# A change to a kernel

A Trainium2 kernel in raw Bass. Each change is traced through the code before it is run; then its result is given, and at the end why.

## The inputs

From the reference program:

~~~python
D_MODEL = 1024
BATCH = 1
SEQ = 256
DEPTH = 2
GDN_HEADS = 4
GDN_DK = 64
GDN_DV = 64
GDN_QK_W = GDN_HEADS * GDN_DK
GDN_V_W = GDN_HEADS * GDN_DV
GDN_QKV_W = 2 * GDN_QK_W + GDN_V_W
GDN_CONV = 4
GDN_CHUNK = 64
S5_WIDTH = 256
S5_GROUP_CH = 16
S5_GROUPS = S5_WIDTH // S5_GROUP_CH
S5_STATE = 64
DIFF_HEADS = 4
DIFF_DQK = 64
DIFF_DV = 2 * DIFF_DQK
DIFF_QK_W = DIFF_HEADS * 2 * DIFF_DQK
DIFF_V_W = DIFF_HEADS * DIFF_DV
Q_BLOCK = 128
MIX_WIDTH = GDN_V_W + S5_WIDTH + DIFF_V_W
IN_SIZES = (GDN_QKV_W, GDN_V_W, GDN_HEADS, GDN_HEADS, S5_WIDTH, DIFF_QK_W, DIFF_QK_W, DIFF_V_W)
IN_WIDTH = sum(IN_SIZES)
PEER_HEADS = 8
PEER_DQ = 128
PEER_DHALF = PEER_DQ // 2
N_KEYS = 128
N_EXPERTS = N_KEYS * N_KEYS
PEER_TOPK = 16
PEER_BLOCK = 128
NORM_EPS = 1e-6
kernel_name = "hybrid_gdn_s5_diffattn_peer"
~~~

The reference program's inputs, by name, type and shape:

~~~text
x: float32 [1, 256, 1024]
norm1_g: float32 [2, 1024]
w_in: float32 [2, 1024, 2824]
gdn_conv_w: float32 [2, 4, 768]
gdn_a_log: float32 [2, 4]
gdn_dt_bias: float32 [2, 4]
gdn_norm_g: float32 [2, 64]
s5_lambda_re: float32 [2, 16, 64]
s5_lambda_im: float32 [2, 16, 64]
s5_b_re: float32 [2, 16, 64, 16]
s5_b_im: float32 [2, 16, 64, 16]
s5_c_re: float32 [2, 16, 16, 64]
s5_c_im: float32 [2, 16, 16, 64]
s5_d: float32 [2, 256]
s5_log_step: float32 [2, 16]
s5_glu_w: float32 [2, 256, 512]
s5_glu_b: float32 [2, 512]
diff_lq1: float32 [2, 64]
diff_lk1: float32 [2, 64]
diff_lq2: float32 [2, 64]
diff_lk2: float32 [2, 64]
diff_norm_g: float32 [2, 128]
w_out: float32 [2, 1024, 1024]
norm2_g: float32 [2, 1024]
peer_wq: float32 [2, 1024, 1024]
peer_keys: float32 [2, 8, 2, 128, 64]
peer_u: float32 [2, 16384, 1024]
peer_v: float32 [2, 16384, 1024]
final_g: float32 [1024]
~~~

## The kernel

This version passes the check below. Parts that the changes do not touch are left out, as marked.

~~~python
from contextlib import ExitStack
import numpy as np
import concourse.bass as bass
from concourse import mybir
P = 128
D = 1024
KT = D // P
SEQ = 256
TB = SEQ // P
DEPTH = 2
HEADS = 4
DK = 64
CONV = 4
QKV = 3 * HEADS * DK
CT = QKV // P
GROUPS, GCH, NSTATE = 16, 16, 64
ROUNDS = 3
MT = GROUPS * NSTATE // P
DV2 = 128
PH = 8
NKEY = 128
TOPK = 16
NEXP = NKEY * NKEY
EPS = 1e-6
BLK = 256
NEG = -1.0e30
LOWEST = -3.0e38
F32 = mybir.dt.float32
U32 = mybir.dt.uint32
ALU = mybir.AluOpType
ACT = mybir.ActivationFunctionType
AX = mybir.AxisListType.X
IN_COLS = {"u": 1032, "qkv0": 0, "qkv1": 256, "qkv2": 512, "z": 768,
           "v0": 2312, "v1": 2568, "q0": 1288, "q1": 1544, "k0": 1800, "k1": 2056}
BLOCKS = list(IN_COLS) + [f"out{i}" for i in range(4)] + [f"wq{i}" for i in range(4)]
NB = len(BLOCKS)
RING = 8
FIRST_SLOT = RING - NB % RING
def slot(n):
    return (n + FIRST_SLOT) % RING
FILLS = ["u", "qkv0", "qkv1", "qkv2", "ab", "z", "v0", "v1", "q0", "q1", "k0", "k1"]
def fields(*pairs):
    at, out = 0, {}
    for name, n in pairs:
        out[name] = (at, at + n)
        at += n
    return out, at
COLS, NCOLS = fields(("g1", KT), ("conv", CT * CONV), ("lre", MT), ("lim", MT), ("lst", MT), ("dsk", 2),
                     ("wab", KT * 8), ("bre", 2 * P), ("bim", 2 * P), ("cre", MT * 32), ("cim", MT * 32),
                     ("glu", 2 * 512))
ROWS, NROWS = fields(("alog", HEADS), ("dt", HEADS), ("gng", DK), ("lq1", 64), ("lk1", 64), ("lq2", 64),
                     ("lk2", 64), ("dng", DV2), ("glb", 512), ("g2", D), ("laminit", 1), ("lamrest", 1),
                     ("expoff", 1), ("pad", 1))
LEVELS = 7
CST, NCST = fields(("ident", P), ("tri", P), ("negT", P), ("negq", P), ("lev", LEVELS * P), ("iota", TOPK))
class Signal:
    def __init__(self, sem, per_layer, start=0):
        self.sem, self.per_layer, self.start = sem, per_layer, start
    def __call__(self, layer, k):
        return self.sem, layer * self.per_layer + (k + self.start)
def build(nc, x, w_blocks, cols_d, rows_d, keys_d, u_tab, v_tab, cst_d, fin_d, out):
    with ExitStack() as ctx:
        _build(nc, ctx, x, w_blocks, cols_d, rows_d, keys_d, u_tab, v_tab, cst_d, fin_d, out)
def _build(nc, ctx, x, w_blocks, cols_d, rows_d, keys_d, u_tab, v_tab, cst_d, fin_d, out):
    def sb(name, shape, dt=F32):
        return ctx.enter_context(nc.sbuf_tensor(name, shape, dt))
    def signal(name, per_layer, start=0):
        return Signal(ctx.enter_context(nc.semaphore(name)), per_layer, start)
    h = sb("h", [P, TB, D])
    hn = sb("hn", [P, TB, D])
    hnT = sb("hnT", [P, KT, SEQ])
# ... lines 72 to 78 left out
    def col(name):
        return cols[:, COLS[name][0]:COLS[name][1]]
    def row(name):
        return rows[:, ROWS[name][0]:ROWS[name][1]]
    def const(name):
        return cst[:, CST[name][0]:CST[name][1]]
# ... lines 85 to 87 left out
    wring = big[:, 0:16384].rearrange("p (s k c) -> p s k c", s=RING, k=KT)
# ... lines 89 to 91 left out
    def scratch(n):
        a = taken[0]
        taken[0] += n
        assert taken[0] <= 32768, taken[0]
        return big[:, a:a + n]
# ... lines 97 to 113 left out
    dec, LT, ML, TI, TIT, XM, QK = (
        [mats[c][i] for c in range(TB)] for i in range(7))
    keyT = [convd[:, 3 * c:3 * c + 3, :].rearrange("p k (g t) -> p k g t", g=2) for c in range(TB)]
    sreg = scores[:, :, :, :].rearrange("p b h n -> p (b h n)")
# ... lines 118 to 127 left out
    glu_t = uT
    kd = kb[:, 0, :]
    unew = zbuf
# ... lines 131 to 138 left out
    def tiny(n, dt=F32):
        a = sm[0]
        sm[0] += n
        assert sm[0] <= 1024
        return small[:, a:a + n] if dt == F32 else small[:, a:a + n].bitcast(dt)
# ... lines 144 to 157 left out
    dss = tiny(8)
# ... lines 159 to 172 left out
    MX = (0, 8, 12, 16)
    ps = ctx.enter_context(nc.psum_tensor("ps", [P, 8, 512], F32))
    def bank(i):
        return ps[:, i, :]
    cst_in = signal("cst_in", 0)
    x_in = signal("x_in", 0)
    params_in = signal("params_in", 3 * 16)
    slot_blocks = [len([n for n in range(NB) if slot(n) == s]) for s in range(RING)]
    w_in = [signal(f"w_in{s}", 16 * slot_blocks[s]) for s in range(RING)]
    w_used = signal("w_used", NB)
# ... lines 183 to 185 left out
    out_done = signal("out_done", 0)
    h_ready = signal("h_ready", 1, start=1)
    ss_ready = signal("ss_ready", 3)
    inv_ready = signal("inv_ready", 3)
    rstd_ready = signal("rstd_ready", 3)
    hn_ready = signal("hn_ready", 3)
    tr_done = signal("tr_done", 12)
    trT_ready = signal("trT_ready", 12)
    fill_done = signal("fill_done", len(FILLS))
    fill_act = signal("fill_act", len(FILLS))
    pads_ready = signal("pads_ready", 1)
    step_ready = signal("step_ready", 1)
    half_angle = signal("half_angle", 1)
    sines_ready = signal("sines_ready", 1)
# ... lines 200 to 235 left out
    vnew_done = signal("vnew_done", TB)
    vnew_ready = signal("vnew_ready", TB)
    kd_ready = signal("kd_ready", 1)
    state_done = signal("state_done", 1)
# ... lines 240 to 250 left out
    pd_ready = signal("pd_ready", ROUNDS)
    pT_done = signal("pT_done", ROUNDS)
    pT_ready = signal("pT_ready", ROUNDS)
    ao_done = signal("ao_done", TB)
    ao_inv = signal("ao_inv", 1)
    ao_root = signal("ao_root", 1)
    mix_ready = signal("mix_ready", 1)
    proj_done = signal("proj_done", 4)
    resid = signal("resid", 4)
    pq_done = signal("pq_done", 5)
    pq_ready = signal("pq_ready", 5)
    sc_done = signal("sc_done", 5)
    sc_ready = signal("sc_ready", 1 + PH)
    xy_ready = signal("xy_ready", 2)
    y_init = signal("y_init", 1)
    NG = PH * TB
# ... lines 267 to 282 left out
    def nat_tanh(j):
        return nat[:, :, :].rearrange("p b c -> p (b c)")[:, j * SEQ:(j + 1) * SEQ]
    @block.sync
    def _(sp):
        sp.dma_start(cst[:, :], cst_d).then_inc(cst_in.sem, 16)
        sp.dma_start(h[:, :, :], x.rearrange("o (b p) d -> p (o b) d", p=P)).then_inc(x_in.sem, 16)
        with sp.Fori(0, DEPTH) as layer:
# ... lines 290 to 294 left out
            for n in range(NB):
# ... lines 296 to 299 left out
                sp.dma_start(wring[:, slot(n), :, :].rearrange("p k c -> p (k c)"),
                             w_blocks[bass.ds(layer * NB + n, 1), :, :].rearrange("o p c -> p (o c)")
                             ).then_inc(w_in[slot(n)].sem, 16)
        sp.wait_ge(*params_free(DEPTH, 0))
        sp.dma_start(row("g2"), fin_d).then_inc(fin_in.sem, 16)
        sp.wait_ge(final_ready.sem, 1)
        sp.dma_start(out.rearrange("o (b p) d -> p (o b) d", p=P), hn[:, :, :]).then_inc(out_done.sem, 16)
        sp.wait_ge(out_done.sem, 16)
    @block.tensor
    def _(pe):
        def mm(o, a, b, start=True, stop=True):
            return nc.tensor.matmul(o, a, b, start=start, stop=stop, skip_group_check=True)
        def turn(o, a):
            return nc.tensor.transpose(o, a, ident)
        def turn_block(src, t):
            for b in range(2):
                for k in range(4):
                    ins = turn(bank(2 * t + b)[:, k * P:(k + 1) * P], src[:, t, (4 * b + k) * P:(4 * b + k + 1) * P])
                ins.then_inc(tr_done.sem, 1)
        def turn_tokens(src, banks):
            for b in range(4):
                for k in range(2):
                    for t in range(TB):
                        ins = turn(bank(banks[b])[:, (2 * k + t) * P:(2 * k + t + 1) * P],
                                   src[:, t, (2 * b + k) * P:(2 * b + k + 1) * P])
                ins.then_inc(tr_done.sem, 1)
        def block_in(layer, n):
            pe.wait_ge(*w_in[slot(n)](layer, 16 * (n // RING + 1)))
        def fill_wait(layer, f):
            prev = f - 4
            if prev >= 0:
                pe.wait_ge(*fill_act(layer, prev + 1))
        def fill(layer, f):
            name = FILLS[f]
            o = bank(4 + f % 4)
            fill_wait(layer, f)
            if name == "ab":
                for t in range(TB):
                    for k in range(KT):
                        ins = mm(o[:, 8 * t:8 * t + 8], hnT[:, k, t * P:(t + 1) * P],
                                 col("wab").rearrange("p (k c) -> p k c", k=KT)[:, k, :], k == 0, k == KT - 1)
                ins.then_inc(fill_done.sem, 1)
                return
            n = BLOCKS.index(name)
            w = wring[:, slot(n), :, :]
            block_in(layer, n)
            for j in range(2):
                for k in range(KT):
                    if name[0] in "zv":
                        ins = mm(o[:, j * 256:(j + 1) * 256], hnT[:, k, j * P:(j + 1) * P], w[:, k, :],
                                 k == 0, k == KT - 1)
                    else:
                        ins = mm(o[:, j * 256:(j + 1) * 256], w[:, k, j * P:(j + 1) * P], hnT[:, k, :],
                                 k == 0, k == KT - 1)
            ins.then_inc(fill_done.sem, 1)
            pe.wait_ge(*fill_done(layer, f + 1))
            pe.sem_inc(w_used.sem, 1)
        def bu(layer, m):
            if m >= 3:
                pe.wait_ge(*bu_used(layer, m - 2))
            r = slice(32 * (m % 4), 32 * (m % 4) + 32)
            for i, name in enumerate(("bre", "bim")):
                ins = mm(bank(m % 3)[:, 256 * i:256 * i + 256],
                         col(name).rearrange("p (c n) -> p c n", c=2)[r, m // 4, :], uT[r, m // 4, :])
            ins.then_inc(bu_done.sem, 1)
        def y_part(layer, m):
            pe.wait_ge(*state_ready(layer, m + 1))
            if m == 0:
                pe.wait_ge(*cz_ready(layer, 1))
            for i, cz in enumerate((cz_re, cz_im)):
                ins = mm(bank(3)[:, 256 * (m // 4):256 * (m // 4) + 256], cz[:, m, :], s5st[:, m % 2, i, :],
                         m % 4 == 0 and i == 0, m % 4 == 3 and i == 1)
            ins.then_inc(y_acc.sem, 1)
        pe.wait_ge(cst_in.sem, 16)
        pe.sem_inc(v_used.sem, TOPK)
        pe.sem_inc(params_free.sem, 1)
        with pe.Fori(0, DEPTH) as layer:
            pe.wait_ge(*hn_ready(layer, 1))
            turn_tokens(hn, (4, 5, 6, 7))
            pe.wait_ge(*params_in(layer, 48))
            pe.wait_ge(*trT_ready(layer, 4))
            fill(layer, 0)
            pe.wait_ge(*fill_act(layer, 1))
            for m in range(3):
                bu(layer, m)
            for f in range(1, len(FILLS)):
                fill(layer, f)
# ... lines 387 to 392 left out
            for c in range(TB):
                ins = mm(bank(0)[:, 4 * c:4 * c + 4], tri, gg[:, c, :])
            for c in range(TB):
                for hd in range(HEADS):
                    ins = mm(bank(1 + c)[:, hd * P:(hd + 1) * P], XM[c][:, hd, :], tri)
            ins.then_inc(gcum_done.sem, 1)
            pe.wait_ge(*fill_act(layer, len(FILLS)))
# ... lines 400 to 406 left out
            def glu(t):
                for k in range(2):
                    ins = mm(bank(3 + 4 * t), s5w[:, k, t * P:(t + 1) * P],
                             col("glu").rearrange("p (k n) -> p k n", k=2)[:, k, :], k == 0, k == 1)
                ins.then_inc(glu_done.sem, 1)
# ... lines 412 to 454 left out
            def att_turn(r):
                pe.wait_ge(*pd_ready(layer, r + 1))
                if r == 0:
                    pe.wait_ge(*att_max(layer, ROUNDS))
                elif r == 2:
                    pe.wait_ge(*pT_ready(layer, 1))
                for i in range(4):
                    src = (prob0[:, i, 0, :] if r == 0 else
                           prob1[:, 2 * (r - 1) + i // 2, 0, (i % 2) * P:(i % 2 + 1) * P])
                    ins = turn(bank(7 if r == 1 else 3)[:, i * P:(i + 1) * P], src)
                ins.then_inc(pT_done.sem, 1)
            def att_values(t):
                pe.wait_ge(*pT_ready(layer, 2 if t == 0 else 3))
                for hd in range(HEADS):
                    for kb_ in range(t + 1):
                        lhs = pT0[:, hd // 2, hd % 2, :] if t == 0 else pT1[:, hd, kb_, :]
                        ins = mm(bank(7 if t == 0 else 3)[:, hd * P:(hd + 1) * P], lhs,
                                 vbuf[:, kb_, hd * P:(hd + 1) * P], kb_ == 0, kb_ == t)
                ins.then_inc(ao_done.sem, 1)
            between = {1: [lambda: att_scores(0)], 2: [lambda: att_scores(1)], 3: [lambda: att_scores(2)],
                       4: [lambda: att_turn(0)], 5: [lambda: att_turn(1), lambda: att_turn(2)],
                       6: [lambda: att_values(0)]}
            for lv in range(1, LEVELS):
                for c in range(TB):
                    pe.wait_ge(*t_ready(layer, TB * (lv - 1) + c + 1))
                    for hd in range(HEADS):
                        ins = mm(bank(4 * c)[:, hd * P:(hd + 1) * P], ML[c][:, hd, :], TI[c][:, hd, :])
                    ins.then_inc(x_done.sem, 1)
                for c in range(TB):
                    pe.wait_ge(*x_ready(layer, TB * (lv - 1) + c + 1))
                    for hd in range(HEADS):
                        ins = mm(bank(4 * c + 1)[:, hd * P:(hd + 1) * P], XM[c][:, hd, :], TIT[c][:, hd, :])
                        if lv < LEVELS - 1:
                            ins = mm(bank(4 * c + 2)[:, hd * P:(hd + 1) * P], TIT[c][:, hd, :], XM[c][:, hd, :])
                    ins.then_inc(upd_done.sem, 1)
                for step in between[lv]:
                    step()
            def solve(c, rhs):
                for hd in range(HEADS):
                    ins = mm(bank(4 * c)[:, hd * DK:(hd + 1) * DK], TIT[c][:, hd, :], rhs[:, hd * DK:(hd + 1) * DK])
                ins.then_inc(vnew_done.sem, 1)
            def inside(c):
                for hd in range(HEADS):
                    ins = mm(bank(4 * c + 2)[:, hd * DK:(hd + 1) * DK], QK[c][:, hd, :],
                             unew[:, c, hd * DK:(hd + 1) * DK])
                ins.then_inc(gout_done.sem, 1)
            pe.wait_ge(*rhs_ready(layer, 1))
            pe.wait_ge(*t_ready(layer, TB * LEVELS))
            solve(0, nat[:, 0, 512:768])
            att_values(1)
            pe.wait_ge(*vnew_ready(layer, 1))
            pe.wait_ge(*kd_ready(layer, 1))
            for g in range(2):
                ins = mm(bank(1)[:, g * P:(g + 1) * P], kd[:, g * P:(g + 1) * P], unew[:, 0, g * P:(g + 1) * P])
            ins.then_inc(state_done.sem, 1)
            inside(0)
            pe.wait_ge(*sbd_ready(layer, 1))
            for i, kind in enumerate((2, 0)):
                for g in range(2):
                    ins = mm(bank(5)[:, 256 * i + g * P:256 * i + (g + 1) * P], keyT[1][:, kind, g, :],
                             XM[0][:, g, :])
            ins.then_inc(inter_done.sem, 1)
            pe.wait_ge(*rhs_ready(layer, 2))
            solve(1, nat[:, 1, 512:768])
            pe.wait_ge(*vnew_ready(layer, 2))
            inside(1)
            def project(t, half):
                for i in (2 * half, 2 * half + 1):
                    n = BLOCKS.index(f"out{i}")
                    if t == 0:
                        block_in(layer, n)
                    for k in range(KT):
                        ins = mm(bank(4 + 2 * t + half)[:, 256 * (i % 2):256 * (i % 2) + 256],
                                 hnT[:, k, t * P:(t + 1) * P], wring[:, slot(n), k, :], k == 0, k == KT - 1)
                ins.then_inc(proj_done.sem, 1)
            pe.wait_ge(*mix_ready(layer, 1))
            for t in range(TB):
                turn_block(hn, t)
            pe.wait_ge(*trT_ready(layer, 6))
            project(0, 0)
            project(0, 1)
            pe.wait_ge(*trT_ready(layer, 8))
            project(1, 0)
            pe.wait_ge(*hn_ready(layer, 2))
            turn_block(hn, 0)
            pe.wait_ge(*trT_ready(layer, 10))
            n = BLOCKS.index("wq0")
            block_in(layer, n)
            for k in range(KT):
                ins = mm(bank(4)[:, 0:P], wring[:, slot(n), k, 0:P], hnT[:, k, 0:P], k == 0, k == KT - 1)
            ins.then_inc(pq_done.sem, 1)
            pe.wait_ge(*pq_ready(layer, 1))
            for a in range(2):
                r = slice(64 * a, 64 * a + 64)
                ins = mm(bank(4 + a)[:, 0:NKEY], diag[r, 0, :], keysT[r, 0, :])
            ins.then_inc(sc_done.sem, 1)
            project(1, 1)
            pe.wait_ge(*proj_done(layer, 4))
            pe.sem_inc(w_used.sem, 4)
            pe.wait_ge(*hn_ready(layer, 3))
            turn_block(hn, 1)
            pe.wait_ge(*trT_ready(layer, 12))
            pe.wait_ge(*sc_ready(layer, 1))
            for i in range(4):
                n = BLOCKS.index(f"wq{i}")
                if i > 0:
                    block_in(layer, n)
                for j in range(2):
                    for k in range(KT):
                        ins = mm(bank(4 + i % 2)[:, 256 * j:256 * j + 256], wring[:, slot(n), k, j * P:(j + 1) * P],
                                 hnT[:, k, :], k == 0, k == KT - 1)
                ins.then_inc(pq_done.sem, 1)
                pe.wait_ge(*pq_done(layer, i + 2))
# ... lines 568 to 571 left out
                for j in range(2):
                    for t in range(TB):
                        for a in range(2):
                            r = slice(64 * a, 64 * a + 64)
                            ins = mm(bank(6 + a)[:, (2 * t + j) * P:(2 * t + j + 1) * P],
                                     qpT[r, 2 * i + j, t * P:(t + 1) * P], keysT[r, 2 * i + j, :])
                ins.then_inc(sc_done.sem, 1)
# ... lines 579 to 595 left out
    def _(dve):
        V = nc.vector
        fence = V.drain
        def norm_tokens(layer, which, c):
            dve.wait_ge(*ss_ready(layer, which))
            V.tensor_scalar(rstd[:, c], ss[:, c], 1.0 / D, EPS, ALU.mult, ALU.add)
            fence()
            V.reciprocal(rstd[:, c], rstd[:, c]).then_inc(inv_ready.sem, 1)
            dve.wait_ge(*rstd_ready(layer, which))
        def bc(a, shape):
            return a.broadcast_to(shape)
        def conv(layer, j):
            dve.wait_ge(*fill_act(layer, 2 + j // 2))
            V.tensor_scalar(convd[:, j, :], raw[:, j, 0:SEQ], convh[:, 4 * j:4 * j + 1], None, ALU.mult)
            for w in range(1, CONV):
                fence()
                ins = V.scalar_tensor_tensor(convd[:, j, :], raw[:, j, w:w + SEQ], convh[:, 4 * j + w:4 * j + w + 1],
                                             convd[:, j, :], ALU.mult, ALU.add)
            ins.then_inc(conv_done.sem, 1)
        def silu(layer, j):
            dve.wait_ge(*conv_tanh(layer, j + 1))
            V.scalar_tensor_tensor(convd[:, j, :], nat_tanh(j), 1.0, convd[:, j, :], ALU.add,
                                   ALU.mult).then_inc(silu_ready.sem, 1)
# ... lines 619 to 622 left out
        with dve.Fori(0, DEPTH) as layer:
# ... lines 624 to 692 left out
            while n < SEQ:
                pc, psn = pw[0] if n in (1, 4, 16, 64) else pw[1]
                nc_, ns_ = pw[1] if n in (1, 4, 16, 64) else pw[0]
                A = s5a.rearrange("p (m t) -> p m t", m=MT)[:, :, 0:n]
                B = s5b.rearrange("p (m t) -> p m t", m=MT)[:, :, 0:n]
# ... lines 698 to 728 left out
            for m in range(MT):
                dve.wait_ge(*bu_done(layer, m + 1))
                o = bank(m % 3).rearrange("p (r t) -> p r t", r=2)
                A = s5a[:, 0:512].rearrange("p (r t) -> p r t", r=2)
                B = s5b[:, 0:512].rearrange("p (r t) -> p r t", r=2)
                R = s5a[:, 512:1024].rearrange("p (r t) -> p r t", r=2)
                S = s5b[:, 512:1024].rearrange("p (r t) -> p r t", r=2)
# ... lines 736 to 801 left out
            fence()
            V.reciprocal(qkn, qkn).then_inc(qk_inv.sem, 1)
            dve.wait_ge(*qk_root(layer, 1))
            V.tensor_scalar(qkn[:, :, 0:4], qkn[:, :, 0:4], DK ** -0.5, None, ALU.mult)
# ... lines 806 to 816 left out
            dve.wait_ge(*glu_done(layer, 1))
            V.tensor_tensor(s5a[:, 0:512], bank(3), row("glb"), ALU.add).then_inc(glu_pre.sem, 1)
            dve.wait_ge(*z_tanh(layer, 1))
            V.scalar_tensor_tensor(glu_t, glu_t, 1.0, zbuf, ALU.add, ALU.mult)
# ... lines 821 to 824 left out
            for c in range(TB):
# ... lines 826 to 834 left out
                fence()
                V.tensor_tensor(TIT[c], idb, TIT[c], ALU.subtract).then_inc(t1T_ready.sem, 1)
            for c in range(TB):
                dve.wait_ge(*t1_done(layer, c + 1))
                V.tensor_copy(TI[c], bank(4 * c + 2).rearrange("p (h i) -> p h i", h=HEADS)).then_inc(t_ready.sem, 1)
            def glu_second():
                dve.wait_ge(*glu_done(layer, 2))
                V.tensor_tensor(s5b[:, 0:512], bank(7), row("glb"), ALU.add).then_inc(glu_pre.sem, 1)
            def glu_out():
                for t in range(TB):
                    s = s5a if t == 0 else s5b
                    dve.wait_ge(*glu_tanh(layer, t + 1))
                    V.tensor_scalar(s[:, 256:512], s[:, 256:512], 0.5, 0.5, ALU.mult, ALU.add)
                    fence()
                    V.tensor_tensor(hn[:, t, 256:512], s[:, 0:256], s[:, 256:512], ALU.mult)
                fence()
            def probs_of(r):
                return prob0 if r == 0 else prob1[:, 2 * r - 2:2 * r]
            def att_mask(r):
# ... lines 854 to 866 left out
                fence()
                V.tensor_scalar(mr, mr, -(DK ** -0.5), None, ALU.mult).then_inc(att_max.sem, 1)
            def att_diff(r):
                if r == 0:
# ... lines 871 to 895 left out
            for lv in range(1, LEVELS):
                for c in range(TB):
                    b4 = [bank(4 * c + i).rearrange("p (h i) -> p h i", h=HEADS) for i in range(3)]
                    dve.wait_ge(*upd_done(layer, TB * (lv - 1) + c + 1))
                    V.tensor_tensor(TIT[c], TIT[c], b4[1], ALU.subtract)
                    if lv < LEVELS - 1:
                        V.tensor_tensor(TI[c], TI[c], b4[2], ALU.subtract)
# ... lines 903 to 906 left out
            V.sem_inc(rhs_ready.sem, 1)
            V.tensor_tensor(kd.rearrange("p (h d) -> p h d", h=HEADS),
                            nat[:, 0, 256:512].rearrange("p (h d) -> p h d", h=HEADS),
                            bc(dec[0][:, :, P - 1:P], [P, HEADS, DK]), ALU.mult)
            V.memset(XM[0][:, :, :], 0.0)
            V.drain().then_inc(kd_ready.sem, 1)
            ao = hn[:, :, 512:1024]
            dve.wait_ge(*ao_done(layer, 1))
            V.tensor_copy(ao[:, 0, :], bank(7))
            dve.wait_ge(*state_done(layer, 1))
            for g in range(2):
                for i in range(2):
                    r = slice(64 * i, 64 * i + 64)
                    V.tensor_copy(XM[0][r, g, r], bank(1)[r, g * P + 64 * i:g * P + 64 * i + 64])
            V.drain().then_inc(sbd_ready.sem, 1)
            dve.wait_ge(*ao_done(layer, 2))
            V.tensor_copy(ao[:, 1, :], bank(3))
            dve.wait_ge(*inter_done(layer, 1))
            egb = bc(eg[:, 1, :][:, :, None], [P, HEADS, DK])
            inter = [s5a[:, i * 256:(i + 1) * 256] for i in range(2)]
            for i in range(2):
                V.tensor_tensor(inter[i].rearrange("p (h d) -> p h d", h=HEADS),
                                bank(5)[:, 256 * i:256 * i + 256].rearrange("p (h d) -> p h d", h=HEADS), egb, ALU.mult)
            fence()
            V.tensor_tensor(nat[:, 1, 512:768], nat[:, 1, 512:768], inter[0], ALU.subtract).then_inc(rhs_ready.sem, 1)
            sq = sreg[:, 2048:3072].rearrange("p (b c) -> p b c", b=TB)
            V.tensor_tensor(sq, ao, ao, ALU.mult)
            fence()
            V.tensor_reduce(dss.rearrange("p (b h) -> p b h", b=TB), sq.rearrange("p b (h e) -> p b h e", h=HEADS), AX, ALU.add)
            fence()
            V.tensor_scalar(dss, dss, 1.0 / DV2, EPS, ALU.mult, ALU.add)
            fence()
            V.reciprocal(dss, dss).then_inc(ao_inv.sem, 1)
            og = s5b[:, 0:512].rearrange("p (b c) -> p b c", b=TB)
            og2 = s5b[:, 512:1024].rearrange("p (b c) -> p b c", b=TB)
            dve.wait_ge(*gout_done(layer, 1))
            V.tensor_copy(og[:, 0, :], bank(2)[:, 0:256])
            dve.wait_ge(*gout_done(layer, 2))
            V.tensor_tensor(og[:, 1, :], inter[1], bank(6)[:, 0:256], ALU.add)
            fence()
            V.tensor_tensor(og2, og, og, ALU.mult)
            fence()
            V.tensor_reduce(gss, og2.rearrange("p b (h d) -> p b h d", h=HEADS), AX, ALU.add)
            fence()
            V.tensor_scalar(gss, gss, 1.0 / DK, EPS, ALU.mult, ALU.add)
            fence()
            V.reciprocal(gss, gss).then_inc(go_inv.sem, 1)
            dve.wait_ge(*ao_root(layer, 1))
            V.tensor_scalar(dss, dss, row("lamrest"), None, ALU.mult)
            fence()
            for t in range(TB):
                for hd in range(HEADS):
                    a = ao[:, t, hd * P:(hd + 1) * P]
                    V.scalar_tensor_tensor(a, a, dss[:, 4 * t + hd:4 * t + hd + 1], row("dng"), ALU.mult, ALU.mult)
            dve.wait_ge(*go_root(layer, 1))
            for t in range(TB):
                o4 = og[:, t, :].rearrange("p (h d) -> p h d", h=HEADS)
                V.tensor_tensor(o4, o4, bc(gss[:, t, :][:, :, None], [P, HEADS, DK]), ALU.mult)
                fence()
                V.tensor_tensor(o4, o4, bc(row("gng")[:, None, :], [P, HEADS, DK]), ALU.mult)
            fence()
            V.tensor_tensor(hn[:, :, 0:256], og, glu_t, ALU.mult)
            V.drain().then_inc(mix_ready.sem, 1)
            def second_norm(t):
                for half in range(2):
                    dve.wait_ge(*proj_done(layer, 2 * t + half + 1))
                    hh = h[:, t, 512 * half:512 * half + 512]
                    V.tensor_tensor(hh, hh, bank(4 + 2 * t + half), ALU.add).then_inc(resid.sem, 1)
                norm_tokens(layer, 2 + t, slice(t, t + 1))
                dve.wait_ge(*trT_ready(layer, 8))
                V.scalar_tensor_tensor(hn[:, t, :], h[:, t, :], rstd[:, t:t + 1], row("g2"), ALU.mult,
                                       ALU.mult).then_inc(hn_ready.sem, 1)
            second_norm(0)
            def top(layer, head, t, lead=False):
                dve.wait_ge(*sc_ready(layer, 1 if lead else head + 2))
                if lead:
                    V.tensor_copy(expoff, row("expoff"))
                else:
                    V.tensor_copy(scur, scores[:, t, bass.ds(head, 1), :].rearrange("p o (a n) -> p (o a) n", a=2))
                fence()
# ... lines 987 to 1072 left out
        fence()
        V.reciprocal(rstd, rstd).then_inc(final_inv.sem, 1)
        dve.wait_ge(final_root.sem, 1)
        dve.wait_ge(fin_in.sem, 16)
# ... lines 1077 to 1080 left out
    def _(act):
        S = nc.scalar
        fence = S.drain
        def squares(sig):
            for t in range(TB):
                S.activation(hn[:, t, :], h[:, t, :], ACT.Square, accum_out=ss[:, t:t + 1])
            S.drain().then_inc(sig.sem, 1)
        act.wait_ge(cst_in.sem, 16)
        act.wait_ge(x_in.sem, 16)
        with act.Fori(0, DEPTH) as layer:
# ... lines 1091 to 1100 left out
            for b in range(4):
                act.wait_ge(*tr_done(layer, b + 1))
                for k in range(2):
                    S.activation(hnT[:, 2 * b + k, :], bank(4 + b)[:, 256 * k:256 * k + 256], ACT.Copy,
                                 scale=col("g1")[:, 2 * b + k:2 * b + k + 1])
                S.drain().then_inc(trT_ready.sem, 1)
            act.wait_ge(*pads_ready(layer, 1))
            dests = {f"qkv{i}": raw[:, 2 * i:2 * i + 2, 3:3 + SEQ] for i in range(3)}
            dests |= {"u": uT, "z": zbuf, "v0": vbuf[:, :, 0:256], "v1": vbuf[:, :, 256:512],
                     "q0": qT[:, 0:2, :], "q1": qT[:, 2:4, :], "k0": kT[:, 0:2, :], "k1": kT[:, 2:4, :]}
            for f, name in enumerate(FILLS):
                act.wait_ge(*fill_done(layer, f + 1))
                o = bank(4 + f % 4)
                if name == "ab":
                    S.activation(ab, o[:, 0:16].rearrange("p (b c) -> p b c", b=TB), ACT.Copy).then_inc(fill_act.sem, 1)
                else:
                    S.activation(dests[name], o.rearrange("p (b c) -> p b c", b=2), ACT.Copy).then_inc(fill_act.sem, 1)
                j = f - 5
                if 0 <= j < CT:
# ... lines 1120 to 1153 left out
            def glu_gates():
                for t in range(TB):
                    s = s5a if t == 0 else s5b
                    act.wait_ge(*glu_pre(layer, t + 1))
                    S.activation(s[:, 256:512], s[:, 256:512], ACT.Tanh, scale=0.5).then_inc(glu_tanh.sem, 1)
            def att_exps(r):
                prob = (prob0 if r == 0 else prob1[:, 2 * r - 2:2 * r]).rearrange("p h m k -> p (h m) k")
                act.wait_ge(*att_max(layer, r + 1))
                for i in range(MX[r + 1] - MX[r]):
                    at = MX[r] + i
                    S.activation(prob[:, i, :], prob[:, i, :], ACT.Exp, bias=mx[:, at:at + 1],
                                 scale=DK ** -0.5, accum_out=zsum[:, at:at + 1])
                S.drain().then_inc(att_exp.sem, 1)
            def att_copy(r):
                act.wait_ge(*pT_done(layer, r + 1))
                if r == 0:
                    S.activation(pT0, bank(3).rearrange("p (b g q) -> p b g q", b=2, g=2), ACT.Copy).then_inc(pT_ready.sem, 1)
                else:
                    S.activation(pT1.rearrange("p h c q -> p (h c q)")[:, 512 * (r - 1):512 * r],
                                 bank(7 if r == 1 else 3), ACT.Copy).then_inc(pT_ready.sem, 1)
            between = {1: [glu_gates], 2: [lambda: att_exps(0)], 3: [lambda: att_exps(1)],
                       4: [lambda: att_exps(2)], 5: [lambda: att_copy(0)], 6: [lambda: att_copy(1), lambda: att_copy(2)]}
            for lv in range(1, LEVELS):
                for c in range(TB):
                    act.wait_ge(*x_done(layer, TB * (lv - 1) + c + 1))
                    S.activation(XM[c], bank(4 * c).rearrange("p (h i) -> p h i", h=HEADS), ACT.Copy).then_inc(x_ready.sem, 1)
                for step in between[lv]:
                    step()
            for c in range(TB):
                act.wait_ge(*vnew_done(layer, c + 1))
                S.activation(unew[:, c, :], bank(4 * c)[:, 0:256], ACT.Copy).then_inc(vnew_ready.sem, 1)
            act.wait_ge(*ao_inv(layer, 1))
            S.activation(dss, dss, ACT.Sqrt).then_inc(ao_root.sem, 1)
            act.wait_ge(*go_inv(layer, 1))
            S.activation(gss, gss, ACT.Sqrt).then_inc(go_root.sem, 1)
            def copy_block(turn_no, t):
                for b in range(2):
                    act.wait_ge(*tr_done(layer, 4 * turn_no + 2 * t + b + 1))
                    S.activation(hnT[:, 4 * b:4 * b + 4, t * P:(t + 1) * P],
                                 bank(2 * t + b).rearrange("p (k t) -> p k t", k=4), ACT.Copy)
                    S.drain().then_inc(trT_ready.sem, 1)
            def second_norm(t):
                act.wait_ge(*resid(layer, 2 * t + 2))
                S.activation(hn[:, t, :], h[:, t, :], ACT.Square, accum_out=ss[:, t:t + 1])
                S.drain().then_inc(ss_ready.sem, 1)
                act.wait_ge(*inv_ready(layer, 2 + t))
                S.activation(rstd[:, t:t + 1], rstd[:, t:t + 1], ACT.Sqrt).then_inc(rstd_ready.sem, 1)
                copy_block(2, t)
                for j in range(2):
                    S.activation(bank(2 * t + j), hn[:, t, 512 * j:512 * j + 512], ACT.Copy)
                S.drain().then_inc(xy_ready.sem, 1)
            for t in range(TB):
                copy_block(1, t)
            second_norm(0)
            act.wait_ge(*pq_done(layer, 1))
            S.activation(diag[:, 0, :], bank(4)[:, 0:P], ACT.Copy).then_inc(pq_ready.sem, 1)
            act.wait_ge(*sc_done(layer, 1))
            for a in range(2):
                S.activation(scur[:, a, :], bank(4 + a)[:, 0:NKEY], ACT.Copy)
            S.drain().then_inc(sc_ready.sem, 1)
            second_norm(1)
            for i in range(4):
                act.wait_ge(*pq_done(layer, i + 2))
                S.activation(qpT[:, 2 * i:2 * i + 2, :], bank(4 + i % 2).rearrange("p (b t) -> p b t", b=2), ACT.Copy).then_inc(pq_ready.sem, 1)
                act.wait_ge(*sc_done(layer, i + 2))
                for a in range(2):
                    S.activation(scores[:, :, 2 * i:2 * i + 2, a * NKEY:(a + 1) * NKEY],
                                 bank(6 + a).rearrange("p (t h n) -> p t h n", t=TB, h=2), ACT.Copy)
                S.drain().then_inc(sc_ready.sem, 2)
            def softmax(layer, head, t):
                n = head * TB + t
                act.wait_ge(*top_ready(layer, n + 1))
                S.activation(gate[:, t, :], gate[:, t, :], ACT.Exp, accum_out=gz[:, t:t + 1])
                S.drain().then_inc(gexp_ready.sem, 1)
            def gates(layer, head, t):
                n = head * TB + t
                act.wait_ge(*gelu_arg(layer, n + 1))
                S.activation(gt[:, t, :], gt[:, t, :], ACT.Tanh, scale=float(np.sqrt(2.0 / np.pi))).then_inc(gelu_tanh.sem, 1)
                act.wait_ge(*p_ready(layer, n + 1))
                for k in range(TOPK):
                    act.wait_ge(*v_used(layer, n * TOPK + (k - 3)))
                    S.activation(diag[:, k % 4, :], ident, ACT.Copy, scale=pk[:, t, k:k + 1]).then_inc(diag_ready.sem, 1)
            with act.Fori(0, PH) as head:
                for t in range(TB):
# ... lines 1238 to 1244 left out
    def _(pool):
        def gather(dst, table, index, done):
            nc.gpsimd.indirect_dma_start(dst, None, table, bass.IndirectOffsetOnAxis(ap=index, axis=0)
                                         ).then_inc(done.sem, 16)
        def u_rows(layer, n, t, slots, first=False):
            for k in slots:
                pool.wait_ge(*dot_done(layer, (n - 1) * TOPK + (k + 1)))
                pool.sem_inc(pool_gate.sem, 1)
                if first and k >= TOPK // 2 and k % 2 == 0:
                    pool.wait_ge(*w_used(layer, NB - (TOPK - k) // 2 + 1))
                    pool.sem_inc(pool_gate.sem, 1)
                gather(uring[:, k, :], u_tab, ids[:, t, k:k + 1], u_in[k])
        def v_rows(layer, n, t, slots):
            for k in slots:
                pool.wait_ge(*v_used(layer, (n - 1) * TOPK + (k + 1)))
                pool.sem_inc(pool_gate.sem, 1)
                gather(vring[:, k, :], v_tab, ids[:, t, k:k + 1], v_in[k])
        def group(layer, n, t):
            pool.wait_ge(*ids_ready(layer, n + 1))
            pool.sem_inc(pool_gate.sem, 1)
            u_rows(layer, n, t, range(TOPK))
            v_rows(layer, n, t, range(TOPK))
# ... lines 1267 to 1281 left out
def kernel(**inputs):
# ... lines 1283 to 1285 left out
    L = DEPTH
    def tiles(w):
        return w.reshape(L, KT, P, -1).transpose(0, 2, 1, 3)
    w_in, w_out, w_q = tiles(a["w_in"]), tiles(a["w_out"]), tiles(a["peer_wq"])
# ... lines 1290 to 1292 left out
    def states(v):
        return v.reshape(L, MT, P).transpose(0, 2, 1)
    cols = np.zeros((L, P, NCOLS), np.float32)
    def put(arr, where, name, value):
        lo, hi = where[name]
        arr[:, :, lo:hi] = value.reshape(L, -1, hi - lo)
# ... lines 1299 to 1333 left out
    for name, value in (("ident", i == j), ("tri", j <= i), ("negT", np.where(j <= i, 0.0, NEG)),
                        ("negq", np.where(i <= j, 0.0, NEG)), ("lev", np.concatenate(levels, 1)),
                        ("iota", np.tile(np.arange(TOPK), (P, 1)))):
# ... lines 1337 to 1344 left out
    args = [nc.dram_tensor(k, v.shape, F32, kind="ExternalInput").ap() for k, v in named.items()]
    args.append(nc.dram_tensor("out_0", (1, SEQ, D), F32, kind="ExternalOutput").ap())
# ... lines 1347 to 1350 left out
~~~

## The check

Each version is built for the chip and then run in the instruction-level simulator with its race detector on. The run must end, and the outputs must be finite and agree with the reference within bounds. A version can fail by a data race, a semaphore race, a deadlock, NaN or inf, wrong values, a read of memory that it has not written, or a refusal by the build. The simulator fills memory that was never written with NaN and refuses most reads of bytes that still belong to an earlier tile. The race detector takes semaphore waits and drains, with what follows from them, as order. Queue order serves between TensorE's matmuls and transposes, except in the row-tile case below; on another engine it does not order a compute instruction's write after an earlier compute instruction's read, whatever the distance. It also counts as data races, when nothing orders them, two engines on one PSUM bank and 32-partition quadrant, reads included; two matmuls from different row tiles of one tiling mode into one bank and quadrant; and two Pool instructions in which different Q7 cores both read or both write the same 16 partitions, the cores being counted from each operand's start partition. A wait on an engine's compute instruction covers its earlier compute instructions. Most reads of SBUF or PSUM bytes last written under another tensor's name are refused, padding included.

## Change 1, to the kernel above

~~~diff
--- before.py
+++ after.py
@@ -189,8 +189,8 @@
     inv_ready = signal("inv_ready", 3)
     rstd_ready = signal("rstd_ready", 3)
     hn_ready = signal("hn_ready", 3)
-    tr_done = signal("tr_done", 12)
-    trT_ready = signal("trT_ready", 12)
+    tr_done = signal("tr_done", 13)
+    trT_ready = signal("trT_ready", 13)
     fill_done = signal("fill_done", len(FILLS))
     fill_act = signal("fill_act", len(FILLS))
     pads_ready = signal("pads_ready", 1)
@@ -254,7 +254,9 @@
     ao_done = signal("ao_done", TB)
     ao_inv = signal("ao_inv", 1)
     ao_root = signal("ao_root", 1)
-    mix_ready = signal("mix_ready", 1)
+    ao_ss = signal("ao_ss", 1)
+    ao_ready = signal("ao_ready", 1)
+    mix_ready = signal("mix_ready", TB)
     proj_done = signal("proj_done", 4)
     resid = signal("resid", 4)
     pq_done = signal("pq_done", 5)
@@ -345,6 +347,8 @@
             block_in(layer, n)
             for j in range(2):
                 for k in range(KT):
+                    if f == 0 and j == 0 and k % 2 == 0:
+                        pe.wait_ge(*trT_ready(layer, k // 2 + 1))
                     if name[0] in "zv":
                         ins = mm(o[:, j * 256:(j + 1) * 256], hnT[:, k, j * P:(j + 1) * P], w[:, k, :],
                                  k == 0, k == KT - 1)
@@ -377,7 +381,6 @@
             pe.wait_ge(*hn_ready(layer, 1))
             turn_tokens(hn, (4, 5, 6, 7))
             pe.wait_ge(*params_in(layer, 48))
-            pe.wait_ge(*trT_ready(layer, 4))
             fill(layer, 0)
             pe.wait_ge(*fill_act(layer, 1))
             for m in range(3):
@@ -491,18 +494,33 @@
                     step()
             def solve(c, rhs):
                 for hd in range(HEADS):
-                    ins = mm(bank(4 * c)[:, hd * DK:(hd + 1) * DK], TIT[c][:, hd, :], rhs[:, hd * DK:(hd + 1) * DK])
+                    ins = mm(bank(0)[:, hd * DK:(hd + 1) * DK], TIT[c][:, hd, :], rhs[:, hd * DK:(hd + 1) * DK])
                 ins.then_inc(vnew_done.sem, 1)
             def inside(c):
                 for hd in range(HEADS):
-                    ins = mm(bank(4 * c + 2)[:, hd * DK:(hd + 1) * DK], QK[c][:, hd, :],
+                    ins = mm(bank(2 - c)[:, hd * DK:(hd + 1) * DK], QK[c][:, hd, :],
                              unew[:, c, hd * DK:(hd + 1) * DK])
                 ins.then_inc(gout_done.sem, 1)
+            def project(t, half, tiles=range(KT)):
+                for i in (2 * half, 2 * half + 1):
+                    n = BLOCKS.index(f"out{i}")
+                    if t == 0:
+                        block_in(layer, n)
+                    for k in tiles:
+                        ins = mm(bank(4 + 2 * t + half)[:, 256 * (i % 2):256 * (i % 2) + 256],
+                                 hnT[:, k, t * P:(t + 1) * P], wring[:, slot(n), k, :],
+                                 i % 2 == 0 and k == (2 if t == 0 else 0), k == (1 if t == 0 else KT - 1))
+                return ins
+            def turn_some(tiles, o):
+                for i, k in enumerate(tiles):
+                    ins = turn(o[:, i * P:(i + 1) * P], hn[:, 0, k * P:(k + 1) * P])
+                ins.then_inc(tr_done.sem, 1)
             pe.wait_ge(*rhs_ready(layer, 1))
             pe.wait_ge(*t_ready(layer, TB * LEVELS))
             solve(0, nat[:, 0, 512:768])
             att_values(1)
             pe.wait_ge(*vnew_ready(layer, 1))
+            turn_some((2, 3), bank(0)[:, 0:256])
             pe.wait_ge(*kd_ready(layer, 1))
             for g in range(2):
                 ins = mm(bank(1)[:, g * P:(g + 1) * P], kd[:, g * P:(g + 1) * P], unew[:, 0, g * P:(g + 1) * P])
@@ -511,33 +529,33 @@
             pe.wait_ge(*sbd_ready(layer, 1))
             for i, kind in enumerate((2, 0)):
                 for g in range(2):
-                    ins = mm(bank(5)[:, 256 * i + g * P:256 * i + (g + 1) * P], keyT[1][:, kind, g, :],
+                    ins = mm(bank(6)[:, 256 * i + g * P:256 * i + (g + 1) * P], keyT[1][:, kind, g, :],
                              XM[0][:, g, :])
             ins.then_inc(inter_done.sem, 1)
+            pe.wait_ge(*trT_ready(layer, 5))
+            project(0, 0, (2, 3))
             pe.wait_ge(*rhs_ready(layer, 2))
             solve(1, nat[:, 1, 512:768])
             pe.wait_ge(*vnew_ready(layer, 2))
             inside(1)
-            def project(t, half):
-                for i in (2 * half, 2 * half + 1):
-                    n = BLOCKS.index(f"out{i}")
-                    if t == 0:
-                        block_in(layer, n)
-                    for k in range(KT):
-                        ins = mm(bank(4 + 2 * t + half)[:, 256 * (i % 2):256 * (i % 2) + 256],
-                                 hnT[:, k, t * P:(t + 1) * P], wring[:, slot(n), k, :], k == 0, k == KT - 1)
-                ins.then_inc(proj_done.sem, 1)
+            pe.wait_ge(*ao_ready(layer, 1))
+            turn_some((4, 5, 6, 7), bank(7))
+            project(0, 1, (2, 3))
+            pe.wait_ge(*trT_ready(layer, 6))
+            for half in range(2):
+                project(0, half, (4, 5, 6, 7))
             pe.wait_ge(*mix_ready(layer, 1))
-            for t in range(TB):
-                turn_block(hn, t)
-            pe.wait_ge(*trT_ready(layer, 6))
-            project(0, 0)
-            project(0, 1)
-            pe.wait_ge(*trT_ready(layer, 8))
-            project(1, 0)
+            turn_some((0, 1), bank(0)[:, 0:256])
+            pe.wait_ge(*mix_ready(layer, 2))
+            turn_block(hn, 1)
+            pe.wait_ge(*trT_ready(layer, 7))
+            for half in range(2):
+                project(0, half, (0, 1)).then_inc(proj_done.sem, 1)
+            pe.wait_ge(*trT_ready(layer, 9))
+            project(1, 0).then_inc(proj_done.sem, 1)
             pe.wait_ge(*hn_ready(layer, 2))
             turn_block(hn, 0)
-            pe.wait_ge(*trT_ready(layer, 10))
+            pe.wait_ge(*trT_ready(layer, 11))
             n = BLOCKS.index("wq0")
             block_in(layer, n)
             for k in range(KT):
@@ -548,12 +566,12 @@
                 r = slice(64 * a, 64 * a + 64)
                 ins = mm(bank(4 + a)[:, 0:NKEY], diag[r, 0, :], keysT[r, 0, :])
             ins.then_inc(sc_done.sem, 1)
-            project(1, 1)
+            project(1, 1).then_inc(proj_done.sem, 1)
             pe.wait_ge(*proj_done(layer, 4))
             pe.sem_inc(w_used.sem, 4)
             pe.wait_ge(*hn_ready(layer, 3))
             turn_block(hn, 1)
-            pe.wait_ge(*trT_ready(layer, 12))
+            pe.wait_ge(*trT_ready(layer, 13))
             pe.wait_ge(*sc_ready(layer, 1))
             for i in range(4):
                 n = BLOCKS.index(f"wq{i}")
@@ -910,39 +928,40 @@
                             bc(dec[0][:, :, P - 1:P], [P, HEADS, DK]), ALU.mult)
             V.memset(XM[0][:, :, :], 0.0)
             V.drain().then_inc(kd_ready.sem, 1)
-            ao = hn[:, :, 512:1024]
-            dve.wait_ge(*ao_done(layer, 1))
-            V.tensor_copy(ao[:, 0, :], bank(7))
             dve.wait_ge(*state_done(layer, 1))
             for g in range(2):
                 for i in range(2):
                     r = slice(64 * i, 64 * i + 64)
                     V.tensor_copy(XM[0][r, g, r], bank(1)[r, g * P + 64 * i:g * P + 64 * i + 64])
             V.drain().then_inc(sbd_ready.sem, 1)
-            dve.wait_ge(*ao_done(layer, 2))
-            V.tensor_copy(ao[:, 1, :], bank(3))
+            dve.wait_ge(*ao_ss(layer, 1))
+            V.tensor_scalar(dss, dss, 1.0 / DV2, EPS, ALU.mult, ALU.add)
+            fence()
+            V.reciprocal(dss, dss).then_inc(ao_inv.sem, 1)
             dve.wait_ge(*inter_done(layer, 1))
             egb = bc(eg[:, 1, :][:, :, None], [P, HEADS, DK])
             inter = [s5a[:, i * 256:(i + 1) * 256] for i in range(2)]
             for i in range(2):
                 V.tensor_tensor(inter[i].rearrange("p (h d) -> p h d", h=HEADS),
-                                bank(5)[:, 256 * i:256 * i + 256].rearrange("p (h d) -> p h d", h=HEADS), egb, ALU.mult)
+                                bank(6)[:, 256 * i:256 * i + 256].rearrange("p (h d) -> p h d", h=HEADS), egb, ALU.mult)
             fence()
             V.tensor_tensor(nat[:, 1, 512:768], nat[:, 1, 512:768], inter[0], ALU.subtract).then_inc(rhs_ready.sem, 1)
-            sq = sreg[:, 2048:3072].rearrange("p (b c) -> p b c", b=TB)
-            V.tensor_tensor(sq, ao, ao, ALU.mult)
-            fence()
-            V.tensor_reduce(dss.rearrange("p (b h) -> p b h", b=TB), sq.rearrange("p b (h e) -> p b h e", h=HEADS), AX, ALU.add)
-            fence()
-            V.tensor_scalar(dss, dss, 1.0 / DV2, EPS, ALU.mult, ALU.add)
-            fence()
-            V.reciprocal(dss, dss).then_inc(ao_inv.sem, 1)
+            dve.wait_ge(*ao_root(layer, 1))
+            V.tensor_scalar(dss, dss, row("lamrest"), None, ALU.mult)
+            fence()
+            for t in range(TB):
+                for hd in range(HEADS):
+                    ins = V.scalar_tensor_tensor(hn[:, t, 512 + hd * P:512 + (hd + 1) * P],
+                                                 bank(7 - 4 * t)[:, hd * P:(hd + 1) * P],
+                                                 dss[:, 4 * t + hd:4 * t + hd + 1], row("dng"), ALU.mult, ALU.mult)
+                if t == 0:
+                    ins.then_inc(ao_ready.sem, 1)
             og = s5b[:, 0:512].rearrange("p (b c) -> p b c", b=TB)
             og2 = s5b[:, 512:1024].rearrange("p (b c) -> p b c", b=TB)
             dve.wait_ge(*gout_done(layer, 1))
             V.tensor_copy(og[:, 0, :], bank(2)[:, 0:256])
             dve.wait_ge(*gout_done(layer, 2))
-            V.tensor_tensor(og[:, 1, :], inter[1], bank(6)[:, 0:256], ALU.add)
+            V.tensor_tensor(og[:, 1, :], inter[1], bank(1)[:, 0:256], ALU.add)
             fence()
             V.tensor_tensor(og2, og, og, ALU.mult)
             fence()
@@ -951,29 +970,22 @@
             V.tensor_scalar(gss, gss, 1.0 / DK, EPS, ALU.mult, ALU.add)
             fence()
             V.reciprocal(gss, gss).then_inc(go_inv.sem, 1)
-            dve.wait_ge(*ao_root(layer, 1))
-            V.tensor_scalar(dss, dss, row("lamrest"), None, ALU.mult)
-            fence()
-            for t in range(TB):
-                for hd in range(HEADS):
-                    a = ao[:, t, hd * P:(hd + 1) * P]
-                    V.scalar_tensor_tensor(a, a, dss[:, 4 * t + hd:4 * t + hd + 1], row("dng"), ALU.mult, ALU.mult)
             dve.wait_ge(*go_root(layer, 1))
             for t in range(TB):
                 o4 = og[:, t, :].rearrange("p (h d) -> p h d", h=HEADS)
                 V.tensor_tensor(o4, o4, bc(gss[:, t, :][:, :, None], [P, HEADS, DK]), ALU.mult)
                 fence()
                 V.tensor_tensor(o4, o4, bc(row("gng")[:, None, :], [P, HEADS, DK]), ALU.mult)
-            fence()
-            V.tensor_tensor(hn[:, :, 0:256], og, glu_t, ALU.mult)
-            V.drain().then_inc(mix_ready.sem, 1)
+                fence()
+                V.tensor_tensor(hn[:, t, 0:256], og[:, t, :], glu_t[:, t, :], ALU.mult)
+                V.drain().then_inc(mix_ready.sem, 1)
             def second_norm(t):
                 for half in range(2):
                     dve.wait_ge(*proj_done(layer, 2 * t + half + 1))
                     hh = h[:, t, 512 * half:512 * half + 512]
                     V.tensor_tensor(hh, hh, bank(4 + 2 * t + half), ALU.add).then_inc(resid.sem, 1)
                 norm_tokens(layer, 2 + t, slice(t, t + 1))
-                dve.wait_ge(*trT_ready(layer, 8))
+                dve.wait_ge(*trT_ready(layer, 9))
                 V.scalar_tensor_tensor(hn[:, t, :], h[:, t, :], rstd[:, t:t + 1], row("g2"), ALU.mult,
                                        ALU.mult).then_inc(hn_ready.sem, 1)
             second_norm(0)
@@ -1179,31 +1191,43 @@
                     S.activation(XM[c], bank(4 * c).rearrange("p (h i) -> p h i", h=HEADS), ACT.Copy).then_inc(x_ready.sem, 1)
                 for step in between[lv]:
                     step()
-            for c in range(TB):
+            def copy_tiles(n, first, tiles, src, t):
+                act.wait_ge(*tr_done(layer, n))
+                S.activation(hnT[:, first:first + tiles, t * P:(t + 1) * P],
+                             src.rearrange("p (k t) -> p k t", k=tiles), ACT.Copy)
+                S.drain().then_inc(trT_ready.sem, 1)
+            def copy_new_values(c):
                 act.wait_ge(*vnew_done(layer, c + 1))
-                S.activation(unew[:, c, :], bank(4 * c)[:, 0:256], ACT.Copy).then_inc(vnew_ready.sem, 1)
+                S.activation(unew[:, c, :], bank(0)[:, 0:256], ACT.Copy).then_inc(vnew_ready.sem, 1)
+            copy_new_values(0)
+            copy_tiles(5, 2, 2, bank(0)[:, 0:256], 0)
+            for t in range(TB):
+                act.wait_ge(*ao_done(layer, t + 1))
+                for hd in range(HEADS):
+                    S.activation(sreg[:, 2048 + t * 512 + hd * P:2048 + t * 512 + (hd + 1) * P],
+                                 bank(7 - 4 * t)[:, hd * P:(hd + 1) * P], ACT.Square,
+                                 accum_out=dss[:, 4 * t + hd:4 * t + hd + 1])
+            S.drain().then_inc(ao_ss.sem, 1)
             act.wait_ge(*ao_inv(layer, 1))
             S.activation(dss, dss, ACT.Sqrt).then_inc(ao_root.sem, 1)
+            copy_new_values(1)
+            copy_tiles(6, 4, 4, bank(7), 0)
             act.wait_ge(*go_inv(layer, 1))
             S.activation(gss, gss, ACT.Sqrt).then_inc(go_root.sem, 1)
-            def copy_block(turn_no, t):
-                for b in range(2):
-                    act.wait_ge(*tr_done(layer, 4 * turn_no + 2 * t + b + 1))
-                    S.activation(hnT[:, 4 * b:4 * b + 4, t * P:(t + 1) * P],
-                                 bank(2 * t + b).rearrange("p (k t) -> p k t", k=4), ACT.Copy)
-                    S.drain().then_inc(trT_ready.sem, 1)
+            copy_tiles(7, 0, 2, bank(0)[:, 0:256], 0)
+            for b in range(2):
+                copy_tiles(8 + b, 4 * b, 4, bank(2 + b), 1)
             def second_norm(t):
                 act.wait_ge(*resid(layer, 2 * t + 2))
                 S.activation(hn[:, t, :], h[:, t, :], ACT.Square, accum_out=ss[:, t:t + 1])
                 S.drain().then_inc(ss_ready.sem, 1)
                 act.wait_ge(*inv_ready(layer, 2 + t))
                 S.activation(rstd[:, t:t + 1], rstd[:, t:t + 1], ACT.Sqrt).then_inc(rstd_ready.sem, 1)
-                copy_block(2, t)
+                for b in range(2):
+                    copy_tiles(10 + 2 * t + b, 4 * b, 4, bank(2 * t + b), t)
                 for j in range(2):
                     S.activation(bank(2 * t + j), hn[:, t, 512 * j:512 * j + 512], ACT.Copy)
                 S.drain().then_inc(xy_ready.sem, 1)
-            for t in range(TB):
-                copy_block(1, t)
             second_norm(0)
             act.wait_ge(*pq_done(layer, 1))
             S.activation(diag[:, 0, :], bank(4)[:, 0:P], ACT.Copy).then_inc(pq_ready.sem, 1)
~~~

### Trace

**Step 1. The diff, in order.**
- `tr_done`/`trT_ready` go from 12 to 13 per layer. `ao_ss` and `ao_ready` are new, and `mix_ready` counts `TB` per layer.
- `fill`: for f = 0, j = 0, even k, it waits `trT_ready` k//2+1. The single wait for 4 before `fill(layer, 0)` goes.
- PE: `solve` always uses bank 0. `inside(c)` uses bank 2−c. `project` takes K tiles. `turn_some` is new. The inter product moves from bank 5 to 6, and counts are renumbered.
- DVE: the copies of banks 7 and 3 to `ao`, the `sq` product and its reduction go. `dss` is now summed elsewhere, and `hn[:, t, 512:]` is written straight from PSUM. `mix_ready` is signalled per t.
- ACT: `copy_block` becomes `copy_tiles`. Squares of banks 7 and 3 go into `sreg[:, 2048:3072]` with `accum_out=dss`, followed by `ao_ss`.

**Step 2. Fill 0.** `turn_tokens` puts its four groups in banks 4..7. ACT raises `trT_ready` to b+1 after draining tiles 2b and 2b+1. `fill(layer, 0)` writes bank 4.
- k=0 waits 1, so ACT is finished with bank 4 and tiles 0,1 exist. k=2 waits 2, k=4 waits 3, k=6 waits 4.
- j=1 follows all four waits.
- Could bank 5 be overwritten early by fill 1? `pe.wait_ge(*fill_act(layer, 1))` precedes it, after all four copies. This closes.

**Step 3. The counters by hand.** Per layer on PE, `tr_done`: 1–4 `turn_tokens`; 5 tiles (2,3); 6 tiles (4..7); 7 tiles (0,1); 8,9 `turn_block(hn, 1)`; 10,11 `turn_block(hn, 0)`; 12,13 `turn_block(hn, 1)`.
ACT's order is 1–4, then `copy_tiles` 5, 6, 7, 8+b, then `10 + 2 * t + b` = 10, 11, 12, 13. PE's waits 5, 6, 7, 9, 11, 13 match, and DVE's moves from 8 to 9. Layer 1 starts at 13 on both. `proj_done` still rises four times, since only the (0,1) pass and the two t=1 calls increment it.

**Step 4. Is the split accumulation right?** For t=0, bank 4:
- i=0, k=2 has start set; k=3 accumulates.
- i=1, k=2 has no start and lands on columns 256:512.

The Trainium skill's PSUM page says `first_mm` clears the written bits of the whole 2 KiB bank over the written quadrants, so i=1's first matmul overwrites and later ones add. Then (4..7) accumulate, then (0,1), each K tile once: 2+4+2 = 8. Bank 5 is the same with i=2,3. For t=1 the start is at even i, k=0.

Does another matmul start in bank 4 or 5 between passes? `solve(1)` now uses bank 0, inter bank 6, `inside(1)` bank 1, and the transposes banks 0, 7, 2, 3. None does.

**Step 5. Are banks 4 and 5 free at the first pass?** Bank 4's last level-6 reader is ACT's XM copy, awaited through `x_ready`. Bank 5's reader is DVE, awaited by `t_ready(layer, TB * LEVELS)`. Bank 6 was last written at level 5 and read before that same wait.

**Step 6. Bank 0.** `solve(0)`; ACT copies; PE waits `vnew_ready` 1; tiles (2,3) are turned there; ACT copies them (trT 5). PE waits trT 5 before `solve(1)`, then `vnew_ready` 2. Tiles (0,1) come only after `mix_ready` 1. Every reuse follows a wait on its reader.

**Step 7. Banks 1, 2 and 6.**
- `inside(1)` writes bank 1. Its earlier reader is DVE's XM[0] copies, drained into `sbd_ready`, which PE awaited.
- DVE reads it after `gout_done` 2. PE's next bank 1 write is after `hn_ready` 2.
- Bank 2 is read by `og` before `mix_ready` 2, and `turn_block(hn, 1)` follows that.
- Bank 6's inter values are read before `rhs_ready` 2; `project(1, 0)` comes much later.

**Step 8. Banks 7 and 3, ACT against DVE.** The removed DVE waits on `ao_done` 1 and 2 need replacement. ACT waits both, squares and drains into `ao_ss`; DVE waits that, so its reads follow PE too. ACT's later accesses before `ao_ready` touch only SBUF and bank 0.
PE's `turn_some((4, 5, 6, 7), bank(7))` waits `ao_ready`, carried by the last t=0 instruction, which covers the earlier three. ACT reads bank 7 again only after `tr_done` 6. Bank 3 is next written after `mix_ready` 2, past a DVE drain. No two engines can meet there.

**Step 9. `dss` values.** Each `accum_out` column is one 128-wide head sum, index 4t+hd, matching the old reduction. Scale plus EPS, fence, reciprocal, `ao_inv`, Sqrt, `ao_root`, times `lamrest`, fence, then the multiply by `row("dng")`. The formula is the same. The multiply has one PSUM tensor input, which VectorE permits; ACT may read PSUM.

**Step 10. `hn` reads.** Tiles (2,3) need `hn[:, 0, 256:512]` from `glu_out`, which ends with a fence. Its call lies in a left-out DVE level line; `rhs_ready` 1 comes after the levels and PE waits for it. Tiles (4..7) wait `ao_ready`; (0,1) wait a drain with `mix_ready` 1; t=1 waits 2.
ACT's `second_norm` Square overwrites `hn[:, 0, :]` after awaiting all its transposes. `hn[:, 1, :]` is likewise safe after `tr_done` 9.

**Step 11. Early writes to `hnT` and `sreg`.** ACT passes every `fill_done` before touching `hnT` again, so the fills' reads are over. The squares begin after `tr_done` 5, which PE issues after `att_values(1)`, so attention's PE reads are complete. DVE's level work is also behind, through `t_ready` and `rhs_ready`.
Whether another view, such as `kb`, shares these bytes is in left-out lines; `kd` is still read after that point. Nothing printed shows a sharing, so the question stays open without evidence.
At the other end, `copy_tiles(10)` overwrites t=0 only after transposes queued behind `project(0, ...)`. MATMULs complete in program order by the TensorE page, so that holds.

**Step 12. Cycles.**
- PE: vnew_ready 1 → turn 5 → kd → state → sbd → inter → trT 5 → rhs 2 → solve 1 → vnew 2 → ao_ready.
- ACT: copy 0, tiles 5, squares, ao_inv, copy 1, tiles 6, go_inv.
- DVE: state_done, ao_ss, ao_inv, inter, rhs 2, ao_root, ao_ready, gout 1, gout 2, go_inv.

ACT's `ao_inv` needs only `state_done` and `ao_ss`. DVE's `ao_root` comes before ACT's wait on `vnew_done` 2. `go_inv` needs `inside(1)`, which precedes PE's `ao_ready` wait. The order is acyclic. `block_in` for out2/out3 is earlier, but its ring predecessors are fills already used.

**Step 13. DVE write after read.** In the per-t tail, each `og` update has a fence before the next, and `og2`'s read was fenced earlier. `dss` is rewritten after the ACT round trip. `glu_t[:, t, :]` fits `uT`'s two-block shape.

**Step 14. Weighing.** No fault follows from the printed lines. The riskiest access is the reuse of bank 7 by `turn_some((4, 5, 6, 7), ...)`, closed by `pe.wait_ge(*ao_ready(layer, 1))`. The residual risk is hidden aliasing of `sreg` or `hnT`. The forecast is a pass.

Verdict before the run: it passes the check (chance of passing: 86 in 100).

### Result

The version passed the check.

## Why change 1 passed

A near version failed with a data race:

~~~text
PsumBankConflict: PSUM bank conflict (core 0): PE WRITE(ps) and the earlier Activation READ(ps) both use PSUM bank 1, partitions 0-31, and nothing orders them: the earlier instruction is Activation instruction #87 and engine PE is only synchronized with Activation instructions through #86.
Prior Instruction I-3107 : ACT Activation wait:S[tr_done]>=R[Activation_tmp_3104] out=[dt.float32@hnT_set+512:[[2048, 128], [256, 2], [1, 128]]] in=[dt.float32@ps_set+768:[[4096, 128], [1, 256]], 0, 1, 0] func=ActivationFunctionType.Copy 
[cut]
~~~

From that version to this one (the hunks that bear on the fault; 3 others are left out):

~~~diff
--- before.py
+++ after.py
@@ -520,7 +519,7 @@
             pe.wait_ge(*t_ready(layer, TB * LEVELS))
             solve(0, nat[:, 0, 512:768])
-            turn_some((2, 3), bank(1)[:, 256:512])
             att_values(1)
             pe.wait_ge(*vnew_ready(layer, 1))
+            turn_some((2, 3), bank(0)[:, 0:256])
             pe.wait_ge(*kd_ready(layer, 1))
             for g in range(2):
@@ -1200,7 +1199,7 @@
             def copy_new_values(c):
                 act.wait_ge(*vnew_done(layer, c + 1))
-                S.activation(unew[:, c, :], bank(0)[:, 256 * c:256 * c + 256], ACT.Copy).then_inc(vnew_ready.sem, 1)
+                S.activation(unew[:, c, :], bank(0)[:, 0:256], ACT.Copy).then_inc(vnew_ready.sem, 1)
             copy_new_values(0)
-            copy_tiles(5, 2, 2, bank(1)[:, 256:512], 0)
+            copy_tiles(5, 2, 2, bank(0)[:, 0:256], 0)
             for t in range(TB):
                 act.wait_ge(*ao_done(layer, t + 1))
~~~

The place most likely to break is the early transpose of tiles 2 and 3 and the PE writes around ACT's copy of it. In the near version `turn_some((2, 3), bank(1)[:, 256:512])` used bank 1, and ACT read it back with `copy_tiles(5, 2, 2, bank(1)[:, 256:512], 0)`. The message's `ps_set+768` is 512 + 256, that slice. The PE instruction is cut; it is likely the state product, `mm(bank(1)[:, g * P:(g + 1) * P], ...)`. PE's last waits before it were `vnew_ready` 1 and `kd_ready`. ACT signals `vnew_ready` 1 from `copy_new_values(0)`, the instruction just before the tile copy. That fits "only synchronized with Activation instructions through #86" while the read is #87.

Different columns do not help. The check counts bank and quadrant, and the Trainium skill's PSUM page says disjoint columns of one bank still collide on the chip.

Here the tiles go to `bank(0)[:, 0:256]`, after `vnew_ready` 1 covers ACT's read of the solved values. The state product stays in bank 1, where ACT has nothing pending. PE next writes bank 0 in `solve(1, ...)`, after `pe.wait_ge(*trT_ready(layer, 5))`, which ACT raises from a drain behind the copy.

The trace in hindsight. Step 6 decided it: it follows bank 0 through `vnew_ready` 1, `trT_ready` 5 and `vnew_ready` 2, the reuse that replaced the near version's bank 1. Step 7 adds that bank 1's earlier reader is DVE, covered by `sbd_ready`.

The recount agrees: 4 + 1 + 1 + 1 + 2 + 2 + 2 = 13 transposes signals per layer, and out0 to out3 are blocks 11 to 14, whose ring predecessors 3 to 6 are all fills.

Step 5 (who raises the last `t_ready`), step 10 (where `glu_out` is called) and step 11 (what shares bytes with `sreg` and `hnT`) rested on left-out lines. The pass settles those doubts for the simulator's check only.

To carry over. When a change places a new PE transpose in a PSUM bank, find the next PE write to that bank, whatever its columns, and check that the wait before it covers the other engine's copy of that transpose rather than an earlier instruction on that engine.
